# A change to a kernel

A Trainium2 kernel in raw Bass. Each change is traced through the code before it is run; then its result is given, and at the end why.

## The inputs

From the reference program:

~~~python
D_MODEL = 1024
BATCH = 1
SEQ = 1024
DEPTH = 1
PLE_DIM = 256
N_HEADS = 16
N_KV_HEADS = 2
HEAD_DIM = 64
GROUP = N_HEADS // N_KV_HEADS
ATTN_WIDTH = N_HEADS * HEAD_DIM
KV_WIDTH = N_KV_HEADS * HEAD_DIM
CONV_WIDTH = D_MODEL
CONV_KERNEL = 31
WINDOW = 128
BLOCK = 128
ROPE_DIM = HEAD_DIM // 4
ROPE_THETA = 500000.0
N_BRANCH = 2
EPS = 1e-6
MAX_POS_OFFSET = 1024
COL_SIZES = (CONV_WIDTH, CONV_WIDTH, CONV_WIDTH,
             ATTN_WIDTH, KV_WIDTH, KV_WIDTH, ATTN_WIDTH,
             D_MODEL, D_MODEL)
IN_WIDTH = sum(COL_SIZES)
kernel_name = "hybrid_conformer_conv_swa_sink_gated_merge"
_drawn_inputs = setup_inputs
def setup_inputs(seed: int = 0) -> dict:
    key = jax.random.key(seed)
    ks = jax.random.split(key, 20)
    f32 = jnp.float32
    x = jax.random.normal(ks[0], (BATCH, SEQ, D_MODEL), f32)
    p = jax.random.normal(ks[1], (DEPTH, BATCH, SEQ, PLE_DIM), f32)
    offsets = jax.random.randint(ks[2], (BATCH, 1), 0, MAX_POS_OFFSET, dtype=jnp.int32)
    positions = offsets + jnp.arange(SEQ, dtype=jnp.int32)[None, :]
    w_in = jax.random.normal(ks[3], (DEPTH, D_MODEL, IN_WIDTH), f32) * D_MODEL ** -0.5
    ln_pre = 1.0 + 0.05 * jax.random.normal(ks[4], (DEPTH, D_MODEL), f32)
    ln_post = 1.0 + 0.05 * jax.random.normal(ks[5], (DEPTH, D_MODEL), f32)
    w_dw = jax.random.normal(ks[6], (DEPTH, CONV_KERNEL, CONV_WIDTH), f32) * CONV_KERNEL ** -0.5
    b_dw = 0.02 * jax.random.normal(ks[7], (DEPTH, CONV_WIDTH), f32)
    conv_ln_g = 1.0 + 0.05 * jax.random.normal(ks[8], (DEPTH, CONV_WIDTH), f32)
    conv_ln_b = 0.02 * jax.random.normal(ks[9], (DEPTH, CONV_WIDTH), f32)
    w_pw = jax.random.normal(ks[10], (DEPTH, CONV_WIDTH, CONV_WIDTH), f32) * CONV_WIDTH ** -0.5
    sinks = 0.5 * jax.random.normal(ks[11], (DEPTH, N_HEADS), f32)
    w_br_conv = jax.random.normal(ks[12], (DEPTH, CONV_WIDTH, D_MODEL), f32) * CONV_WIDTH ** -0.5
    w_br_attn = jax.random.normal(ks[13], (DEPTH, ATTN_WIDTH, D_MODEL), f32) * ATTN_WIDTH ** -0.5
    w_out = jax.random.normal(ks[14], (DEPTH, D_MODEL, D_MODEL), f32) * D_MODEL ** -0.5
    w_ple_gate = jax.random.normal(ks[15], (DEPTH, D_MODEL, D_MODEL), f32) * D_MODEL ** -0.5
    w_ple_proj = jax.random.normal(ks[16], (DEPTH, PLE_DIM, D_MODEL), f32) * PLE_DIM ** -0.5
    return {"x": x, "p": p, "positions": positions, "w_in": w_in, "ln_pre": ln_pre,
            "ln_post": ln_post, "w_dw": w_dw, "b_dw": b_dw, "conv_ln_g": conv_ln_g,
            "conv_ln_b": conv_ln_b, "w_pw": w_pw, "sinks": sinks, "w_br_conv": w_br_conv,
            "w_br_attn": w_br_attn, "w_out": w_out, "w_ple_gate": w_ple_gate,
            "w_ple_proj": w_ple_proj}
def setup_inputs(seed=0):
    import zlib
    import numpy as np
    out = dict(_drawn_inputs(seed))
    spreads = {}
    factors = {'conv_ln_b': 4.323, 'sinks': 8.0}
    for name, (base, spread) in spreads.items():
        noise = np.random.default_rng([zlib.crc32(name.encode()), seed]).standard_normal(out[name].shape)
        drawn = base * np.exp(spread * noise) if base else spread * noise
        out[name] = __import__('jax').numpy.asarray(drawn.astype(out[name].dtype))
    for name, factor in factors.items():
        out[name] = (out[name] * factor).astype(out[name].dtype)
    return out
~~~

## The kernel

This version passes the check below. Parts that the changes do not touch are left out, as marked.

~~~python
from contextlib import ExitStack
import concourse.bass as bass
from concourse import mybir
F32 = mybir.dt.float32
F32R = mybir.dt.float32r
I32 = mybir.dt.int32
U32 = mybir.dt.uint32
ALU = mybir.AluOpType
ACT = mybir.ActivationFunctionType
AX_X = mybir.AxisListType.X
P = 128
D = 1024
S = 1024
KT = D // P
HALF = 512
PLE_KT = 2
TAPS = 31
PAD = TAPS - 1
HEADS = 16
NB = S // P
HD = 64
EPS = 1e-6
SCALE = HD ** -0.5
ROT = 16
FIRST_COLS = 2 * 128
NEG = -3.0e38
MAGIC = 12582912.0
TWO_PI = (6.28125, 0.0019350051879882812, 3.0199159819567e-07)
A0 = 0
K_TILE, V_TILE = 32, 33
Q0 = 34
C0 = 42
# ... lines 33 to 36 left out
H0 = 82
I0 = 98
TILES = 114
WTILES = 98
PLE_STEPS = 2
FIRST = PLE_KT * P
COL = {name: 8 * j for j, name in enumerate(("ln_pre", "ln_post", "ln_g", "ln_b", "b_dw"))}
COL_TAPS = 40
COL_INV = COL_TAPS + KT * TAPS
COL_SGN = COL_INV + 1
NCOL = COL_SGN + 1
def build(nc, dram):
    with ExitStack() as ctx:
        def sem(name):
            return ctx.enter_context(nc.semaphore(name))
        KB = 1024
        start = (nc.sbuf_base + 31) // 32 * 32
        RA, RB, RC, RD, RE = (start + 32 * KB * j for j in range(5))
        W = start + 160 * KB
        G = W + 24 * KB
        def at(name, shape, dt, offset):
            return nc.alloc_sbuf_tensor_at(name, [P] + shape, dt, offset=offset)
# ... lines 59 to 62 left out
        qo = at("qo", [KT, S], F32, RD)
        p_raw = at("p_raw", [PLE_KT, S], F32, RD)
        p_hi = at("p_hi", [PLE_KT, S], F32R, RD + 8 * KB)
        p_lo = at("p_lo", [PLE_KT, S], F32R, RD + 16 * KB)
        u_size = (4 * (PAD + S) + 31) // 32 * 32
        u = [at(f"u{j}", [PAD + S], F32, RD + 32 * KB - u_size * (2 - j)) for j in range(2)]
        kdup = at("kdup", [2, S], F32, RE)
        vkeys = at("vkeys", [NB, P], F32, RE + 8 * KB)
        cos_t = at("cos_t", [S], F32, RE + 12 * KB)
        sin_t = at("sin_t", [S], F32, RE + 16 * KB)
        rtmp = at("rtmp", [S], F32, RE + 20 * KB)
        v_t = at("v_t", [S], F32, RE + 24 * KB)
        k_raw = at("k_raw", [S], F32, RE + 28 * KB)
        probs = [at(f"probs{g}", [HEADS // 2, P], F32, RE + KB * (24, 28)[g]) for g in range(2)]
        packs = [at(f"pack{n}", [S], F32, (RE + 24 * KB, RE + 24 * KB, G + 12 * KB)[n]) for n in range(3)]
        pt_all = at("pt_all", [2, HALF], F32, RE + 16 * KB)
        pt_prev = at("pt_prev", [2, HALF], F32, RE + 20 * KB)
        vstep = at("vstep", [NB - 1, P], F32, RE + 12 * KB)
        o_hi = at("o_hi", [KT, S], F32R, RE)
        o_lo = at("o_lo", [KT, S], F32R, RD)
        merged = at("merged", [KT, S], F32, RA)
        c_hi = at("c_hi", [KT, S], F32R, RB)
        c_lo = at("c_lo", [KT, S], F32R, RC)
        y_hi = at("y_hi", [KT, S], F32R, RE)
        y_lo = at("y_lo", [KT, S], F32R, RD)
        m_hi = at("m_hi", [KT, S], F32R, RB)
        m_lo = at("m_lo", [KT, S], F32R, RA)
# ... lines 90 to 102 left out
        work = at("work", [S], F32, G + 12 * KB)
# ... lines 104 to 119 left out
        psg = ctx.enter_context(nc.psum_tensor("psg", [P, 2, S], F32))
        psb = ctx.enter_context(nc.psum_tensor("psb", [P, 4, HALF], F32))
# ... lines 122 to 134 left out
        ps_free = [sem("ps_free0"), sem("ps_free1")]
# ... lines 136 to 139 left out
        vec = sem("vec")
# ... lines 141 to 156 left out
        full_ready = sem("full_ready")
        hi_ready = sem("hi_ready")
        lo_ready = sem("lo_ready")
        conv_done = sem("conv_done")
        csum_done = sem("csum_done")
        x_again = [sem(f"x_again{n}") for n in range(4)]
        ple_loaded = sem("ple_loaded")
        vstep_ready = sem("vstep_ready")
        half_done = sem("half_done")
        half_free = sem("half_free")
        mean_done = sem("mean_done")
        centred = sem("centred")
        packed = [sem(f"packed{n}") for n in range(3)]
        unpacked = [sem(f"unpacked{n}") for n in range(4)]
        rope_done = sem("rope_done")
        k_dup = sem("k_dup")
        v_turned = sem("v_turned")
        v_ready = sem("v_ready")
        scores_done = sem("scores_done")
        cur_copied = sem("cur_copied")
        prev_used = sem("prev_used")
        max_ready = sem("max_ready")
        exp_done = sem("exp_done")
        probs_ready = sem("probs_ready")
        turned = sem("turned")
        pt_masked = sem("pt_masked")
# ... lines 183 to 190 left out
        XT, PT, WALL, COLS, CONST, POS, SINKS, OUT = (dram[n] for n in (
            "xT", "pT", "weights", "cols", "masks", "positions", "sinks_b", "outT"))
        GATES, PLE = dram["gates"], dram["ple"]
        banks01 = psb[:, 0:2, :].rearrange("p b s -> p (b s)")
        def score_banks(jp):
            return psb[:, 2 * jp:2 * jp + 2, :].rearrange("p b (h k) -> p (b h) k", h=2)
        turn_bank, out_bank = psg[:, 1, 0:HALF], psg[:, 1, HALF:S]
        def four(g, jp):
            return slice(8 * g + 4 * jp, 8 * g + 4 * jp + 4)
        def col(name, k):
            return cols[:, k + COL[name]:k + COL[name] + 1]
        class Chain:
            def __init__(self, eng, s):
                self.eng, self.s, self.base, self.n = eng, s, 0, 0
            def step(self, ins):
                ins.then_inc(self.s, 1)
                self.n += 1
            def wait(self):
                self.eng.wait_ge(self.s, self.base + self.n)
            def enter(self, i, per, first=0):
                self.before, self.per = self.base + self.n, per
                self.base, self.n = (i - first) * per + self.before, 0
            def leave(self, times):
                assert self.n == self.per, (self.n, self.per)
                self.base, self.n = self.before + self.per * times, 0
        def pack_of(j):
            return (0, j + 1) if j < 3 else (1, j - 3) if j < 6 else (2, j - 6)
        def ple_slot(t):
            return (0, 1, None, 0, 1, None, 0, 1)[t]
        def x1_beside(m):
            return ((), (0, 1), (2,), (3,), (4,), (5,), (6,), (7,))[m]
        def early_gates(m):
            return (2 * m, 2 * m + 1) if m < KT // 2 else ()
        def norm_beside(m):
            return ((0,), (1, 2), (3,), (4, 5), (6,), (7,), (), ())[m]
        block = ctx.enter_context(nc.Block())
        @block.sync
        def _(sp):
            def load_weights(step, slot, need=None):
                if need is not None:
                    sp.wait_ge(w_lo_ready, need)
                sp.dma_start(w_raw[:, slot, :], WALL[:, step, :]).then_inc(w_loaded[slot], 16)
# ... lines 233 to 246 left out
            sp.dma_start(k_raw[:].bitcast(I32), POS).then_inc(pos_loaded, 16)
            with sp.Fori(0, Q0 // 2 + 1) as i:
                for j in range(2):
                    load_weights(i * 2 + (PLE_STEPS + j), j, i * 2 + (j + 1))
            def load_tile(t):
                load_weights(t + PLE_STEPS, t % 2, t + 1)
            def pack(j):
                n, c = pack_of(j)
                sp.wait_ge(ps_free[j % 2], (Q0 + j) // 2 + 5)
                for par in range(2):
                    sp.dma_start(packs[n][32 * c + 16 * par:32 * c + 16 * par + ROT, :],
                                 qo[par * HD:par * HD + ROT, j, :]).then_inc(packed[n], 16)
            def unpack(n, part, columns):
                sp.wait_ge(rope_done, part + 1)
                for j in range(KT):
                    c = pack_of(j)[1]
                    for par in range(2 if pack_of(j)[0] == n else 0):
                        sp.dma_start(qo[par * HD:par * HD + ROT, j, columns],
                                     packs[n][32 * c + 16 * par:32 * c + 16 * par + ROT, columns]).then_inc(unpacked[part], 16)
            sp.wait_ge(ps_free[0], K_TILE // 2 + 5)
            for g in range(2):
                for half in range(2):
                    sp.dma_start(kdup[half * HD + ROT:(half + 1) * HD, g, :],
                                 k_raw[g * HD + ROT:(g + 1) * HD, :]).then_inc(k_dup, 16)
            load_tile(Q0 + 2)
            load_tile(Q0 + 3)
            sp.wait_ge(v_turned, 1)
            for g in range(2):
                sp.dma_start(packs[0][ROT * g:ROT * g + ROT, :], k_raw[g * HD:g * HD + ROT, :]).then_inc(packed[0], 16)
            for j in range(3):
                pack(j)
                load_tile(Q0 + 4 + j)
            unpack(0, 0, slice(0, S))
            for g in range(2):
                for half in range(2):
                    sp.dma_start(kdup[half * HD:half * HD + ROT, g, :], packs[0][ROT * g:ROT * g + ROT, :]).then_inc(k_dup, 16)
            sp.wait_ge(unpacked[0], 96)
            sp.wait_ge(k_dup, 128)
            for j in range(3, 6):
                pack(j)
                load_tile(Q0 + 4 + j)
            unpack(1, 1, slice(0, S))
            pack(6)
            load_tile(C0 + 2)
            pack(7)
            unpack(2, 2, slice(0, FIRST_COLS))
            unpack(2, 3, slice(FIRST_COLS, S))
            load_tile(C0 + 3)
            with sp.Fori(C0 // 2 + 2, H0 // 2) as i:
                for j in range(2):
                    load_weights(i * 2 + (PLE_STEPS + j), j, i * 2 + (j + 1))
            for first, tiles in ((H0, H0), (H0 + KT, H0), (I0, H0 + KT), (I0 + KT, H0 + KT)):
                with sp.Fori(0, KT // 2) as i:
                    for j in range(2):
                        load_weights(i * 2 + (tiles + PLE_STEPS + j), j, i * 2 + (first + j + 1))
            def store(h, m):
                sp.wait_ge(out_ready[h], m + 1)
                sp.dma_start(OUT[:, m, h * HALF:(h + 1) * HALF],
                             result[:, m, h * HALF:(h + 1) * HALF]).then_inc(stored, 16)
            for m in range(KT):
                for early in early_gates(m):
# ... lines 308 to 311 left out
        def _(pe):
# ... lines 313 to 342 left out
            def tile(a2, j, rhs_hi, rhs_lo, ready=None, halves=(0, 1), beside=None):
                pe.wait_ge(w_lo_ready, a2 * 2 + (j + PLE_STEPS + 1))
                pe.wait_ge(ps_free[j], a2 + 4)
                product(j, rhs_hi, rhs_lo, ready, wslot=j, halves=halves, beside=beside)
            def pairs(first, last, rhs_hi, rhs_lo, ready=None, halves=(0, 1)):
                with pe.Fori(first // 2, last // 2) as i:
                    tile(i, 0, rhs_hi, rhs_lo, ready, halves)
                    tile(i, 1, rhs_hi, rhs_lo, None, halves)
# ... lines 351 to 365 left out
            def norm_pair(first, rhs_hi, rhs_lo, ready, half, n):
                blocks = (range(NB // 2), range(NB // 2, NB))[n - 3]
                def sum_squares(k):
                    if k == 4:
                        mean_square(sq_used, (n - 1) * KT, blocks)
                def roots(k):
                    if k == 1:
                        broadcast(n, (n - 3,))
                tile(first // 2, 0, rhs_hi, rhs_lo, ready, (half,), sum_squares)
                tile(first // 2, 1, rhs_hi, rhs_lo, None, (half,), roots)
            def mean_square(ready, count, blocks=range(NB), bank=2):
                pe.wait_ge(ready, count)
                for c in blocks:
                    mm = nc.tensor.matmul(psb[:, bank, c:c + 1], sums[:, c * P:(c + 1) * P], ones[:, 0:1],
                                          start=True, stop=True)
                mm.then_inc(msq_done, 1)
            def broadcast(n, banks=(0, 1), source=diag):
                pe.wait_ge(diag_ready, n)
                dg = source[:].rearrange("p c q -> p (c q)")
                for h, bank in enumerate(banks):
                    mm = nc.tensor.matmul(psb[:, bank, :], ones[:], dg[:, h * HALF:(h + 1) * HALF], start=True, stop=True)
                mm.then_inc(bcast_done, 1)
# ... lines 388 to 425 left out
            def turn_values(k):
                if k != 1:
                    return
                pe.wait_ge(ps_free[1], 4 + V_TILE // 2 + 1)
                for c in range(NB):
                    mm = nc.tensor.transpose(psb[:, 2 + c // 4, (c % 4) * P:(c % 4 + 1) * P], v_t[:, c * P:(c + 1) * P], ident[:])
                mm.then_inc(v_turned, 1)
            tile(Q0 // 2, 0, h_hi, h_lo)
            tile(Q0 // 2, 1, h_hi, h_lo, beside=turn_values)
            pairs(Q0 + 2, C0, h_hi, h_lo)
            def scores(p, jp):
                n, g = divmod(p, 2)
                i = 2 * p + jp
                if p == 0 and jp == 0:
                    pe.wait_ge(k_dup, 128)
                    pe.wait_ge(unpacked[0], 96)
                    pe.wait_ge(unpacked[1], 96)
                if p == 1 and jp == 0:
                    pe.wait_ge(unpacked[2], 64)
                if p == 5 and jp == 0:
                    pe.wait_ge(unpacked[3], 64)
                if i == 0:
                    pe.wait_ge(v_ready, 1)
                if i >= 2:
                    pe.wait_ge(prev_used, i - 1)
                for j2 in range(2):
                    for par in range(2):
                        rows = slice(par * HD, par * HD + HD)
                        lo = P if n == 0 else 0
                        mm = nc.tensor.matmul(psb[:, 2 * jp + par, j2 * 2 * P + lo:(j2 + 1) * 2 * P],
                                              qo[rows, 4 * g + 2 * jp + j2, n * P:(n + 1) * P],
                                              kdup[rows, g, n * P - P + lo:(n + 1) * P], start=True, stop=True)
                mm.then_inc(scores_done, 1)
            def turn(p, jp):
                n, g = divmod(p, 2)
                i = 2 * p + jp
                pe.wait_ge(probs_ready, i + 1)
                if i == 0:
                    pe.wait_ge(ps_free[1], C0 // 2 + 4)
                else:
                    pe.wait_ge(pt_copied, i)
                for h in range(4):
                    mm = nc.tensor.transpose(turn_bank[:, h * P:(h + 1) * P], probs[g][:, 4 * jp + h, :], ident[:])
                mm.then_inc(turned, 1)
            def outputs(p, jp):
# ... lines 471 to 484 left out
                for par in range(2 if n > 0 else 0):
                    nc.tensor.matmul(out_bank[par * HD:(par + 1) * HD, jp * 2 * P:(jp + 1) * 2 * P], vstep[:, n - 1, gs],
                                     pt_prev[:, i % 2, par * 2 * P:(par + 1) * 2 * P], start=False,
                                     stop=True).then_inc(pv_done, 1)
            def attention(p):
                n, h = divmod(p, 2)
# ... lines 491 to 499 left out
                if n == 0:
                    pe.wait_ge(ps_free[0], C0 // 2 + 4)
                elif h == 0:
                    pe.wait_ge(half_free, n)
# ... lines 504 to 516 left out
            def attention_end(k):
                if k in (1, 3):
                    turn(2 * NB - 1, k // 3)
                elif k == 6:
                    outputs(2 * NB - 1, 0)
                    outputs(2 * NB - 1, 1)
            def conv_mean(k):
                if k != 1:
                    return
                pe.wait_ge(csum_done, KT + 1)
                for h in range(2):
                    mm = nc.tensor.matmul(psb[:, h, :], ones[:], sums[:, h * HALF:(h + 1) * HALF], start=True, stop=True)
                mm.then_inc(mean_done, 1)
# ... lines 530 to 551 left out
        def _(pool):
# ... lines 553 to 555 left out
            pool.wait_ge(init_done, 1)
            own.wait()
            own.step(nc.gpsimd.tensor_tensor(rstd[:], ones[:, 0:NB], expo[:], ALU.pow))
            def rsqrt(n, c=slice(0, NB)):
                pool.wait_ge(msq_ready, n)
                own.wait()
                nc.gpsimd.tensor_tensor(rstd[:, c], mean_sq[:, c], expo[:, c], ALU.pow).then_inc(rstd_ready, 1)
            rsqrt(1)
            nc.gpsimd.memset(sums[:], 0.0).then_inc(csum_done, 1)
            pool.wait_ge(sin_ready, 1)
            own.step(nc.gpsimd.tensor_tensor(cos_t[:], v_t[:], v_t[:], ALU.mult))
            own.wait()
            nc.gpsimd.tensor_scalar(cos_t[:], cos_t[:], -2.0, 1.0, ALU.mult, ALU.add).then_inc(trig_ready, 1)
            nc.gpsimd.tensor_scalar(sin_t[:], sin_t[:], cols[:, COL_SGN:COL_SGN + 1], None, ALU.mult).then_inc(trig_ready, 1)
            pool.wait_ge(mean_done, 1)
            nc.gpsimd.memset(sums[:], 0.0).then_inc(var_summed, 1)
# ... lines 572 to 575 left out
        def _(act):
            def settled():
                act.nop(nofuse=True)
            def high(a2, j):
                act.wait_ge(w_loaded[j % 2], (a2 + j // 2) * 16 + 32)
                act.wait_ge(tile_done, a2 * 2 + (j + KT - 1))
                nc.scalar.activation(w_hi[:, j % 2, :], w_raw[:, j % 2, :], ACT.Copy).then_inc(w_hi_ready, 1)
            def product_done(a2, j):
                act.wait_ge(tile_done, a2 * 2 + (j + KT + 1))
            def read_out(a2, j):
                act.wait_ge(ps_free[j], a2 + 5)
            def split_high(dst, k, src, scale=1.0):
                settled()
                nc.scalar.activation(dst[:, k, :], src, ACT.Copy, scale=scale).then_inc(hi_ready, 1)
            def spill(dst, slot):
                act.dma_start(dst, ring[:, slot, :]).then_inc(spilled[slot], 16)
# ... lines 592 to 599 left out
            def read_ple(t):
                slot = ple_slot(t)
                src = psb[:, 2:4, :].rearrange("p b s -> p (b s)") if slot is None else psg[:, slot, :]
                freed = ple_free if slot is None else ps_free[slot]
                act.wait_ge(tile_done, t + 1)
                nc.scalar.activation(ple_out[:, t, :], src, ACT.Copy).then_inc(freed, 2 if t >= KT - 2 else 1)
            def spill_ple(t):
                slot = ple_slot(t)
                freed = ple_free if slot is None else ps_free[slot]
                act.wait_ge(freed, (1, 1, 1, 2, 2, 2, 4, 4)[t])
                act.dma_start(PLE[:, t, :], ple_out[:, t, :]).then_inc(ple_spilled[t], 16)
            def square_x(k):
                act.wait_ge(x_loaded[k], 16)
                if k >= 2:
                    act.wait_ge(sq_used, k - 1)
                nc.scalar.activation(squares[k % 2][:], conv[:, k, :], ACT.Square).then_inc(sq_ready, 1)
            def first_high(j, done):
                act.wait_ge(w_loaded[j], 32)
                act.wait_ge(tile_done, done)
                nc.scalar.activation(w_hi[:, j, :], w_raw[:, j, :], ACT.Copy).then_inc(w_hi_ready, 1)
            def h_high(k):
                act.wait_ge(full_ready, k + 1)
                split_high(h_hi, k, conv[:, k, :])
# ... lines 623 to 671 left out
            nc.scalar.activation(sin_t[:], cos_t[:], ACT.Sin)
            nc.scalar.activation(v_t[:], cos_t[:], ACT.Sin, scale=0.5).then_inc(sin_ready, 1)
            with act.Fori(1, KT) as i:
                glu_and_merge(i)
# ... lines 676 to 681 left out
            def query_pair(i, conv_over=False):
                for j in range(2):
                    high(i + Q0 // 2, j + 1)
                    product_done(i + Q0 // 2, j)
                    if conv_over:
                        act.wait_ge(conv_done, KT + 1)
                    settled()
                    nc.scalar.activation(qo[:, i * 2 + j, :], psg[:, j, :], ACT.Copy).then_inc(ps_free[j], 1)
            query_pair(0)
            act.wait_ge(v_turned, 1)
# ... lines 692 to 696 left out
            def copy_scores(p, jp):
                n, g = divmod(p, 2)
                i = 2 * p + jp
                act.wait_ge(scores_done, i + 1)
                if n > 0:
                    act.wait_ge(turned, i - 3)
                nc.scalar.activation(probs[g][:, 4 * jp:4 * jp + 4, :], score_banks(jp)[:, :, P:], ACT.Copy).then_inc(cur_copied, 1)
            def copy_turned(p, jp):
                i = 2 * p + jp
                act.wait_ge(turned, i + 1)
                if i >= 2:
                    act.wait_ge(pv_done, 2 * (i - 1))
                nc.scalar.activation(pt_all[:, i % 2, :], turn_bank, ACT.Copy).then_inc(pt_copied, 1)
            def exps(p):
                g = p % 2
                act.wait_ge(max_ready, p + 1)
                for h in range(8):
                    head = slice(8 * g + h, 8 * g + h + 1)
                    nc.scalar.activation(probs[g][:, h, :], probs[g][:, h, :], ACT.Exp, bias=nmax[:, head], scale=SCALE,
                                         accum_out=denom[:, head])
                g8 = slice(8 * g, 8 * g + 8)
                nc.scalar.activation(esink[:, g8], esink[:, g8], ACT.Exp).then_inc(exp_done, 1)
            def copy_outputs(p):
                n, g = divmod(p, 2)
                act.wait_ge(pv_done, 4 * (p + 1))
                nc.scalar.activation(qo[:, 4 * g:4 * g + 4, n * P:(n + 1) * P],
                                     out_bank.rearrange("p (m q) -> p m q", m=4), ACT.Copy).then_inc(o_ready, 1)
            def gate_half(p):
                n, h = divmod(p, 2)
                half = slice(h * HALF, (h + 1) * HALF)
                if h == 0:
                    act.wait_ge(half_done, n + 1)
                    if n > 0:
                        act.wait_ge(half_free, n)
                else:
                    product_done((C0 + n) // 2, n % 2)
                    if n > 0:
                        act.wait_ge(ps_free[(n - 1) % 2], (C0 + n - 1) // 2 + 5)
                nc.scalar.activation(tanh_t[:, half], psg[:, 0, half], ACT.Tanh, scale=0.5).then_inc(tanh_ready, 1)
            def spill_gate(n):
                read_out((C0 + n) // 2, n % 2)
                spill(GATES[:, n + KT, :], n % 2)
            def next_high(p):
                n, h = divmod(p, 2)
                if h == 1:
                    high((C0 + n) // 2, n % 2 + 2)
# ... lines 743 to 769 left out
            def square_conv(c):
                act.wait_ge(centred, c + 1)
                if c >= 2:
                    act.wait_ge(var_summed, c)
                nc.scalar.activation(ring[:, c % 2, :], conv[:, c, :], ACT.Square).then_inc(sq_made, 1)
# ... lines 775 to 785 left out
            def load_gate(r, slot, a2):
                act.wait_ge(ps_free[slot], a2 + 4)
                act.dma_start(ring[:, slot, :], GATES[:, r, :]).then_inc(gate_loaded[slot], 16)
            def norm_tanh(k):
                act.wait_ge(ln_scaled, k + 1)
                if k >= 2:
                    act.wait_ge(ln_full, k - 1)
                nc.scalar.activation((tanh_t, work)[k % 2][:], conv[:, k, :], ACT.Tanh, bias=half_b[:, k:k + 1],
                                     scale=half_g[:, k:k + 1]).then_inc(ln_tanh, 1)
            def c_high(k):
                act.wait_ge(ln_full, k + 1)
                split_high(c_hi, k, conv[:, k, :], 0.5)
# ... lines 798 to 826 left out
            def x_back(h, k):
                act.dma_start(x_ring[:, k % 4, :], XT[:, k, h * HALF:(h + 1) * HALF]).then_inc(x_again[k % 4], 16)
            for k in range(4):
                x_back(0, k)
            def w_out_tile(a2, j, m, h):
                half = slice(h * HALF, (h + 1) * HALF)
                product_done(a2, j)
                settled()
                nc.scalar.activation(wout[:, m, half], psg[:, j, half], ACT.Copy)
                act.wait_ge(sq_used, m + (h + 1) * KT)
                nc.scalar.activation(square[:], psg[:, j, half], ACT.Square).then_inc(ps_free[j], 1)
                high(a2, j + 2)
            def x1_high(h, k):
                half = slice(h * HALF, (h + 1) * HALF)
                act.wait_ge(full_ready, (3 + h) * KT + k + 1)
                nc.scalar.activation(x1_hi[:, k, half], wout[:, k, half], ACT.Copy).then_inc(hi_ready, 1)
                if (h, k) < (1, KT - 4):
                    x_back(h + (k + 4) // KT, (k + 4) % KT)
            def gate_tile(a2, j, m, h, more=True):
                half = slice(h * HALF, (h + 1) * HALF)
                product_done(a2, j)
                nc.scalar.activation(result[:, m, half], psg[:, j, half], ACT.Tanh, scale=0.5).then_inc(ps_free[j], 1)
                if more:
                    high(a2, j + 2)
# ... lines 851 to 870 left out
        def _(dve):
            own = Chain(dve, vec)
            stt = nc.vector.scalar_tensor_tensor
            def product_done(a2, j):
                dve.wait_ge(tile_done, a2 * 2 + (j + KT + 1))
            def low(step, slot):
                dve.wait_ge(w_hi_ready, step + 1)
                nc.vector.tensor_tensor(w_lo[:, slot, :], w_raw[:, slot, :], w_hi[:, slot, :].bitcast(F32),
                                        ALU.subtract).then_inc(w_lo_ready, 1)
            def tile_low(t):
                low(t + PLE_STEPS, t % 2)
            def split_low(dst, hi, k, src, count, scale=1.0):
                dve.wait_ge(hi_ready, count)
                stt(dst[:, k, :], src, scale, hi[:, k, :].bitcast(F32), ALU.mult, ALU.subtract).then_inc(lo_ready, 1)
            def variance(n, c=slice(0, NB), bank=2):
                dve.wait_ge(msq_done, n)
                nc.vector.tensor_scalar(mean_sq[:, c], psb[:, bank, c], 1.0 / D, EPS, ALU.mult, ALU.add).then_inc(msq_ready, 1)
            def diagonal(n, c=slice(0, NB), into=diag):
                k = c.stop - c.start
                dve.wait_ge(rstd_ready, n)
                nc.vector.tensor_tensor(into[:, 0:k, :], ident[:].rearrange("p (a q) -> p a q", a=1).to_broadcast([P, k, P]),
                                        rstd[:, c].rearrange("p (c a) -> p c a", a=1).to_broadcast([P, k, P]),
                                        ALU.mult).then_inc(diag_ready, 1)
# ... lines 894 to 902 left out
            for k in range(KT):
# ... lines 904 to 907 left out
                else:
                    dve.wait_ge(sq_used, k)
                    nc.vector.tensor_tensor(sums[:], sums[:], sq[:], ALU.add).then_inc(sq_used, 1)
                if k == 3:
                    dve.wait_ge(w_loaded[1], 16)
# ... lines 913 to 932 left out
            own.step(nc.vector.tensor_copy(v_t[:], k_raw[:].bitcast(I32)))
            own.wait()
            own.step(nc.vector.tensor_scalar(cos_t[:], v_t[:], cols[:, COL_INV:COL_INV + 1], None, ALU.mult))
            own.wait()
            own.step(nc.vector.tensor_scalar(sin_t[:], cos_t[:], 0.15915494309189535, MAGIC, ALU.mult, ALU.add))
            own.wait()
            own.step(nc.vector.tensor_scalar(sin_t[:], sin_t[:], MAGIC, None, ALU.subtract))
            tile_low(2)
            for part in TWO_PI:
                own.wait()
                own.step(stt(cos_t[:], sin_t[:], -part, cos_t[:], ALU.mult, ALU.add))
            own.wait()
            nc.vector.tensor_scalar(cos_t[:], cos_t[:], 3.1415925, -3.1415925, ALU.min, ALU.max).then_inc(ang_ready, 1)
            dve.wait_ge(tile_done, KT)
            nc.vector.memset(u[0][:, 0:PAD], 0.0)
            nc.vector.memset(u[1][:, 0:PAD], 0.0).then_inc(conv_done, 1)
            def conv_input(i):
                product_done(i * 2, 1)
                dve.wait_ge(ps_free[0], i * 2 + 5)
                if i >= 2:
                    dve.wait_ge(conv_done, i)
                stt(u[i % 2][:, PAD:], tanh_t[:], 1.0, psg[:, 1, :], ALU.add, ALU.mult).then_inc(ps_free[1], 1)
            def add_to_mean(i):
                dve.wait_ge(conv_done, i + 2)
                dve.wait_ge(csum_done, i + 1)
                nc.vector.tensor_tensor(sums[:], sums[:], conv[:, i, :], ALU.add).then_inc(csum_done, 1)
            def conv_steps():
                for i in range(KT):
                    def tap(j):
                        return cols[:, COL_TAPS + i * TAPS + j:COL_TAPS + i * TAPS + j + 1]
# ... lines 963 to 972 left out
                    for j in range(2, TAPS):
# ... lines 974 to 976 left out
                        yield
                    own.wait()
                    nc.vector.tensor_tensor(acc, acc, work[:], ALU.add).then_inc(conv_done, 1)
                    yield
                add_to_mean(KT - 1)
            steps = conv_steps()
            def taps(n):
                for _ in range(n):
                    next(steps, None)
            for t in range(2, Q0 - 1):
# ... lines 987 to 989 left out
                taps(7 if t % 2 == 0 else 8)
            swap = [p ^ 8 for p in range(32)]
            def rope(n, rows, columns, loaded):
                t, rotated = packs[n][0:rows, columns], rtmp[0:rows, columns]
                dve.wait_ge(packed[n], loaded)
                dve.wait_ge(trig_ready, 2)
                dve.nop(nofuse=True)
                own.step(nc.vector.stream_shuffle(rotated, t, swap))
                own.wait()
                own.step(nc.vector.tensor_tensor(rotated, rotated, sin_t[0:rows, columns], ALU.mult))
                own.step(nc.vector.tensor_tensor(t, t, cos_t[0:rows, columns], ALU.mult))
                own.wait()
                nc.vector.tensor_tensor(t, t, rotated, ALU.add).then_inc(rope_done, 1)
            tile_low(Q0)
            taps(7)
            for j in range(KT):
                tile_low(Q0 + 1 + j)
                taps(7 if j < 2 else 40)
                if j == 3:
                    rope(0, P, slice(0, S), 128)
                if j == 6:
                    rope(1, 96, slice(0, S), 96)
            dve.wait_ge(masks_loaded, 48)
            def heads(ap, n):
                return ap.rearrange("p (a q) -> p a q", a=1).to_broadcast([P, n, P])
            def maxima(p, jp):
                n, g = divmod(p, 2)
                i = 2 * p + jp
                hs = four(g, jp)
                four_probs = probs[g][:, 4 * jp:4 * jp + 4, :]
                dve.wait_ge(cur_copied, i + 1)
                if n == 0:
                    stt(four_probs, heads(upper_q[:], 4), NEG, four_probs, ALU.mult, ALU.add).then_inc(prev_used, 1)
                else:
                    nc.vector.copy_predicated(four_probs, heads(upper_q[:].bitcast(U32), 4),
                                              score_banks(jp)[:, :, 0:P]).then_inc(prev_used, 1)
                dve.wait_ge(prev_used, i + 1)
                own.step(nc.vector.tensor_reduce(smax[:, hs], four_probs, AX_X, ALU.max))
            def with_sinks(p):
                g8 = slice(8 * (p % 2), 8 * (p % 2) + 8)
                own.wait()
                own.step(stt(smax[:, g8], smax[:, g8], SCALE, sinks[:, g8], ALU.mult, ALU.max))
                own.wait()
                own.step(nc.vector.tensor_scalar(nmax[:, g8], smax[:, g8], -1.0, None, ALU.mult))
                own.wait()
                nc.vector.tensor_tensor(esink[:, g8], sinks[:, g8], smax[:, g8], ALU.subtract).then_inc(max_ready, 1)
            def normalise(p):
# ... lines 1037 to 1039 left out
                own.step(nc.vector.tensor_tensor(denom[:, g8], denom[:, g8], esink[:, g8], ALU.add))
                own.wait()
                own.step(nc.vector.reciprocal(rden[:, g8], denom[:, g8]))
                own.wait()
                for jp in range(2):
                    hs = four(g, jp)
# ... lines 1046 to 1049 left out
            def mask_turned(p, jp):
                i = 2 * p + jp
                if p < 2:
                    return
                dve.wait_ge(pt_copied, i + 1)
                dve.wait_ge(pv_done, 2 * (i - 1))
                nc.vector.tensor_tensor(pt_prev[:, i % 2, :].rearrange("p (h q) -> p h q", h=4),
                                        pt_all[:, i % 2, :].rearrange("p (h q) -> p h q", h=4), heads(upper[:], 4),
                                        ALU.mult).then_inc(pt_masked, 1)
            def gate_half(p):
                n, h = divmod(p, 2)
                half = slice(h * HALF, (h + 1) * HALF)
                dve.wait_ge(tanh_ready, p + 1)
                dve.wait_ge(spilled[n % 2], (n // 2) * 16 + 16 * 8)
                stt(ring[:, n % 2, half], tanh_t[:, half], 1.0, psg[:, 0, half], ALU.add, ALU.mult).then_inc(
                    (half_free, ps_free[n % 2])[h], 1)
            def next_low(p):
                n, h = divmod(p, 2)
                if h == 1:
                    tile_low(C0 + n + 2)
            def value_steps():
                dve.wait_ge(v_ready, 1)
                nc.vector.tensor_tensor(vstep[:], vkeys[:, 0:NB - 1, :], vkeys[:, 1:NB, :], ALU.subtract).then_inc(vstep_ready, 1)
            for p in range(2 * NB):
                if p > 0:
                    gate_half(p - 1)
                maxima(p, 0)
                if p == 0:
                    rope(2, 64, slice(0, FIRST_COLS), 64)
                maxima(p, 1)
                with_sinks(p)
                if p == 0:
                    rope(2, 64, slice(FIRST_COLS, S), 64)
                if p == 1:
                    tile_low(C0 + 1)
                if p == 2:
                    value_steps()
                if p > 0:
                    mask_turned(p - 1, 0)
                    next_low(p - 1)
                normalise(p)
                if p > 0:
                    mask_turned(p - 1, 1)
            gate_half(2 * NB - 1)
            next_low(2 * NB - 1)
            mask_turned(2 * NB - 1, 0)
            mask_turned(2 * NB - 1, 1)
            def centre(c):
                dve.wait_ge(mean_done, 1)
                stt(conv[:, c, :], banks01, -1.0 / D, conv[:, c, :], ALU.mult, ALU.add).then_inc(centred, 1)
            def add_to_variance(c):
                dve.wait_ge(sq_made, c + 1)
                dve.wait_ge(var_summed, c + 1)
                nc.vector.tensor_tensor(sums[:], sums[:], ring[:, c % 2, :], ALU.add).then_inc(var_summed, 1)
            own.wait()
            for m in range(KT):
                a2, j = (D0 + m) // 2, m % 2
# ... lines 1107 to 1109 left out
                dve.wait_ge(tanh_ready, m + (2 * KT + 1))
                stt(work[:], tanh_t[:], 1.0, psg[:, j, :], ALU.add, ALU.mult).then_inc(ps_free[j], 1)
                tile_low(D0 + m + 2)
                dve.wait_ge(ps_free[j], a2 + 5)
                nc.vector.tensor_tensor(qo[:, m, :], qo[:, m, :], work[:], ALU.mult).then_inc(full_ready, 1)
                if m < KT // 2:
                    centre(2 * m)
# ... lines 1117 to 1121 left out
            def norm_scale(k):
                dve.wait_ge(bcast_done, 2)
                nc.vector.tensor_tensor(conv[:, k, :], conv[:, k, :], banks01, ALU.mult).then_inc(ln_scaled, 1)
            def norm_finish(k):
                dve.wait_ge(ln_tanh, k + 1)
                own.step(nc.vector.tensor_scalar(conv[:, k, :], conv[:, k, :], col("ln_g", k), col("ln_b", k), ALU.mult, ALU.add))
                own.wait()
                stt(conv[:, k, :], (tanh_t, work)[k % 2][:], 1.0, conv[:, k, :], ALU.add, ALU.mult).then_inc(ln_full, 1)
            def c_low(k):
                split_low(c_lo, c_hi, k, conv[:, k, :], k + (2 * KT + 1), 0.5)
            def gate(a2, j, r):
                product_done(a2, j)
                dve.wait_ge(gate_loaded[j], r * 16)
            for m in range(KT):
# ... lines 1136 to 1145 left out
                gate(a2, j, m // 2 + 1)
                stt(merged[:, m, :], ring[:, j, :], 1.0, psg[:, j, :], ALU.add, ALU.mult).then_inc(ps_free[j], 1)
                tile_low(E0 + m + 2)
            c_low(KT - 1)
            with dve.Fori(0, KT // 2) as i:
                for j in range(2):
                    m = i * 2 + j
                    gate(i + F0 // 2, j, i + 5)
                    dve.wait_ge(lo_ready, m + 3 * KT)
                    nc.vector.tensor_tensor(work[:], psg[:, j, :], ring[:, j, :], ALU.mult).then_inc(ps_free[j], 1)
                    low(i * 2 + (j + F0 + 2 + PLE_STEPS), j)
                    split_low(y_lo, y_hi, m, work[:], m + (3 * KT + 1), 0.5)
            with dve.Fori(0, KT // 2) as i:
                for j in range(2):
                    m = i * 2 + j
                    gate(i + G0 // 2, j, i + 9)
                    dve.wait_ge(full_ready, m + 2 * KT)
                    stt(work[:], ring[:, j, :], 1.0, psg[:, j, :], ALU.add, ALU.mult).then_inc(ps_free[j], 1)
                    dve.wait_ge(ps_free[j], i + (G0 // 2 + 5))
                    nc.vector.tensor_tensor(merged[:, m, :], merged[:, m, :], work[:], ALU.add).then_inc(full_ready, 1)
                    low(i * 2 + (j + G0 + 2 + PLE_STEPS), j)
                    split_low(m_lo, m_hi, m, merged[:, m, :], m + (4 * KT + 1), 0.5)
            own.step(nc.vector.memset(sums[:], 0.0))
            own.wait()
            def add_square(a2, j, m, h):
                half = slice(h * HALF, (h + 1) * HALF)
                dve.wait_ge(ps_free[j], a2 + 5)
                dve.wait_ge(sq_used, m + (h + 1) * KT)
                nc.vector.tensor_tensor(sums[:, half], sums[:, half], square[:], ALU.add).then_inc(sq_used, 1)
            def x1_full(h, k):
                half = slice(h * HALF, (h + 1) * HALF)
                dve.wait_ge(bcast_done, 3 + h)
                own.step(stt(wout[:, k, half], wout[:, k, half], col("ln_post", k), psb[:, h, :], ALU.mult, ALU.mult))
                own.wait()
                dve.wait_ge(x_again[k % 4], 16 * (2 * h + k // 4 + 1))
                nc.vector.tensor_tensor(wout[:, k, half], wout[:, k, half], x_ring[:, k % 4, :], ALU.add).then_inc(full_ready, 1)
            def x1_low(h, k):
                half = slice(h * HALF, (h + 1) * HALF)
                dve.wait_ge(hi_ready, (5 + h) * KT + k + 1)
                nc.vector.tensor_tensor(x1_lo[:, k, half], wout[:, k, half], x1_hi[:, k, half].bitcast(F32),
                                        ALU.subtract).then_inc(lo_ready, 1)
            def some_x1(h, m):
                for k in x1_beside(m):
                    x1_full(h, k)
                for k in x1_beside(m):
                    x1_low(h, k)
            def gate_tiles(h, ms):
                half = slice(h * HALF, (h + 1) * HALF)
                for m in ms:
                    dve.wait_ge(ps_free[m % 2], (I0 + h * KT + m) // 2 + 5)
                    own.step(stt(result[:, m, half], result[:, m, half], 1.0, ple_all[:, m, half], ALU.add, ALU.mult))
                own.wait()
                for m in ms:
                    stt(result[:, m, half], result[:, m, half], 0.5, wout[:, m, half], ALU.mult, ALU.add).then_inc(out_ready[h], 1)
            with dve.Fori(0, KT // 2) as i:
                for j in range(2):
# ... lines 1202 to 1223 left out
SHAPES = {"xT": [P, KT, S], "pT": [P, PLE_KT, S], "weights": [P, PLE_STEPS + WTILES, KT * P], "cols": [P, NCOL],
          "masks": [P, 3, P], "positions": [P, S], "sinks_b": [P, HEADS]}
def kernel(x, p, positions, w_in, ln_pre, ln_post, w_dw, b_dw, conv_ln_g, conv_ln_b,
# ... lines 1227 to 1230 left out
    def k_major(w):
        k, n = w.shape
        return w.reshape(k // P, P, n // P, P).transpose(1, 2, 0, 3).reshape(P, n // P, (k // P) * P)
# ... lines 1234 to 1246 left out
    part, free = np.arange(P)[:, None], np.arange(P)[None, :]
# ... lines 1248 to 1258 left out
    dram = {n: nc.dram_tensor(n, SHAPES[n], mybir.dt.from_np(a.dtype), kind="ExternalInput").ap() for n, a in arrays.items()}
    dram["gates"] = nc.dram_tensor("gates", [P, 3 * KT, S], F32, kind="Internal").ap()
    dram["ple"] = nc.dram_tensor("ple", [P, KT, S], F32, kind="Internal").ap()
    dram["outT"] = nc.dram_tensor("outT", [P, KT, S], F32, kind="ExternalOutput").ap()
# ... lines 1263 to 1267 left out
~~~

## The check

Each version is built for the chip and then run in the instruction-level simulator with its race detector on. The run must end, and the outputs must be finite and agree with the reference within bounds. A version can fail by a data race, a semaphore race, a deadlock, NaN or inf, wrong values, a read of memory that it has not written, or a refusal by the build. The simulator fills memory that was never written with NaN and refuses most reads of bytes that still belong to an earlier tile.

## Change 1, to the kernel above

~~~diff
--- before.py
+++ after.py
@@ -74,7 +74,7 @@
         v_t = at("v_t", [S], F32, RE + 24 * KB)
         k_raw = at("k_raw", [S], F32, RE + 28 * KB)
         probs = [at(f"probs{g}", [HEADS // 2, P], F32, RE + KB * (24, 28)[g]) for g in range(2)]
-        packs = [at(f"pack{n}", [S], F32, (RE + 24 * KB, RE + 24 * KB, G + 12 * KB)[n]) for n in range(3)]
+        packs = [at(f"pack{n}", [S], F32, RE + 24 * KB) for n in range(2)]
         pt_all = at("pt_all", [2, HALF], F32, RE + 16 * KB)
         pt_prev = at("pt_prev", [2, HALF], F32, RE + 20 * KB)
         vstep = at("vstep", [NB - 1, P], F32, RE + 12 * KB)
@@ -166,8 +166,9 @@
         half_free = sem("half_free")
         mean_done = sem("mean_done")
         centred = sem("centred")
-        packed = [sem(f"packed{n}") for n in range(3)]
-        unpacked = [sem(f"unpacked{n}") for n in range(4)]
+        packed = [sem(f"packed{n}") for n in range(2)]
+        unpacked = [sem(f"unpacked{n}") for n in range(2)]
+        last_roped = sem("last_roped")
         rope_done = sem("rope_done")
         k_dup = sem("k_dup")
         v_turned = sem("v_turned")
@@ -214,7 +215,7 @@
                 assert self.n == self.per, (self.n, self.per)
                 self.base, self.n = self.before + self.per * times, 0
         def pack_of(j):
-            return (0, j + 1) if j < 3 else (1, j - 3) if j < 6 else (2, j - 6)
+            return (0, j + 1) if j < 3 else (1, j - 3)
         def ple_slot(t):
             return (0, 1, None, 0, 1, None, 0, 1)[t]
         def x1_beside(m):
@@ -256,13 +257,13 @@
                 for par in range(2):
                     sp.dma_start(packs[n][32 * c + 16 * par:32 * c + 16 * par + ROT, :],
                                  qo[par * HD:par * HD + ROT, j, :]).then_inc(packed[n], 16)
-            def unpack(n, part, columns):
-                sp.wait_ge(rope_done, part + 1)
-                for j in range(KT):
+            def unpack(n):
+                sp.wait_ge(rope_done, n + 1)
+                for j in range(3 * n, 3 * n + 3):
                     c = pack_of(j)[1]
-                    for par in range(2 if pack_of(j)[0] == n else 0):
-                        sp.dma_start(qo[par * HD:par * HD + ROT, j, columns],
-                                     packs[n][32 * c + 16 * par:32 * c + 16 * par + ROT, columns]).then_inc(unpacked[part], 16)
+                    for par in range(2):
+                        sp.dma_start(qo[par * HD:par * HD + ROT, j, :],
+                                     packs[n][32 * c + 16 * par:32 * c + 16 * par + ROT, :]).then_inc(unpacked[n], 16)
             sp.wait_ge(ps_free[0], K_TILE // 2 + 5)
             for g in range(2):
                 for half in range(2):
@@ -276,7 +277,7 @@
             for j in range(3):
                 pack(j)
                 load_tile(Q0 + 4 + j)
-            unpack(0, 0, slice(0, S))
+            unpack(0)
             for g in range(2):
                 for half in range(2):
                     sp.dma_start(kdup[half * HD:half * HD + ROT, g, :], packs[0][ROT * g:ROT * g + ROT, :]).then_inc(k_dup, 16)
@@ -285,14 +286,8 @@
             for j in range(3, 6):
                 pack(j)
                 load_tile(Q0 + 4 + j)
-            unpack(1, 1, slice(0, S))
-            pack(6)
-            load_tile(C0 + 2)
-            pack(7)
-            unpack(2, 2, slice(0, FIRST_COLS))
-            unpack(2, 3, slice(FIRST_COLS, S))
-            load_tile(C0 + 3)
-            with sp.Fori(C0 // 2 + 2, H0 // 2) as i:
+            unpack(1)
+            with sp.Fori(C0 // 2 + 1, H0 // 2) as i:
                 for j in range(2):
                     load_weights(i * 2 + (PLE_STEPS + j), j, i * 2 + (j + 1))
             for first, tiles in ((H0, H0), (H0 + KT, H0), (I0, H0 + KT), (I0 + KT, H0 + KT)):
@@ -441,9 +436,9 @@
                     pe.wait_ge(unpacked[0], 96)
                     pe.wait_ge(unpacked[1], 96)
                 if p == 1 and jp == 0:
-                    pe.wait_ge(unpacked[2], 64)
+                    pe.wait_ge(last_roped, 2)
                 if p == 5 and jp == 0:
-                    pe.wait_ge(unpacked[3], 64)
+                    pe.wait_ge(last_roped, 3)
                 if i == 0:
                     pe.wait_ge(v_ready, 1)
                 if i >= 2:
@@ -1000,6 +995,17 @@
                 own.step(nc.vector.tensor_tensor(t, t, cos_t[0:rows, columns], ALU.mult))
                 own.wait()
                 nc.vector.tensor_tensor(t, t, rotated, ALU.add).then_inc(rope_done, 1)
+            def rope_in_place(j, columns):
+                dve.wait_ge(ps_free[j % 2], (Q0 + j) // 2 + 5)
+                t, rotated, kept = qo[:, j, columns], rtmp[:, columns], work[:, columns]
+                dve.nop(nofuse=True)
+                own.step(nc.vector.stream_shuffle(rotated, t, swap))
+                own.wait()
+                own.step(nc.vector.tensor_tensor(rotated, rotated, sin_t[:, columns], ALU.mult))
+                own.step(nc.vector.tensor_tensor(kept, t, cos_t[:, columns], ALU.mult))
+                own.wait()
+                own.step(nc.vector.tensor_tensor(t[0:ROT], kept[0:ROT], rotated[0:ROT], ALU.add))
+                nc.vector.tensor_tensor(t[HD:HD + ROT], kept[HD:HD + ROT], rotated[HD:HD + ROT], ALU.add).then_inc(last_roped, 1)
             tile_low(Q0)
             taps(7)
             for j in range(KT):
@@ -1009,6 +1015,8 @@
                     rope(0, P, slice(0, S), 128)
                 if j == 6:
                     rope(1, 96, slice(0, S), 96)
+            rope_in_place(KT - 2, slice(0, S))
+            rope_in_place(KT - 1, slice(0, FIRST_COLS))
             dve.wait_ge(masks_loaded, 48)
             def heads(ap, n):
                 return ap.rearrange("p (a q) -> p a q", a=1).to_broadcast([P, n, P])
@@ -1074,12 +1082,10 @@
                 if p > 0:
                     gate_half(p - 1)
                 maxima(p, 0)
-                if p == 0:
-                    rope(2, 64, slice(0, FIRST_COLS), 64)
                 maxima(p, 1)
                 with_sinks(p)
                 if p == 0:
-                    rope(2, 64, slice(FIRST_COLS, S), 64)
+                    rope_in_place(KT - 1, slice(FIRST_COLS, S))
                 if p == 1:
                     tile_low(C0 + 1)
                 if p == 2:
~~~

### Trace

1. The diff, in order.
- `packs` shrinks from three tensors to two, both at `RE + 24 KB`. The old third one, at `G + 12 KB`, is gone.
- `packed` and `unpacked` become two semaphores each, and `last_roped` is new.
- `pack_of` maps only j = 0..5.
- `unpack(n)` moves whole rows of tiles 3n..3n+2.
- SP loses packs 6 and 7, their unpacks and `load_tile(C0 + 2)`, `load_tile(C0 + 3)`. Its `Fori` starts one trip earlier.
- PE waits on `last_roped` 2 at p = 1 and 3 at p = 5.
- DVE gains `rope_in_place`, using `qo`, `rtmp`, `work`, `sin_t`, `cos_t`. It is called for tile 6, for tile 7 columns 0..255, and in p = 0 for tile 7 columns 256..1023. Both `rope(2, ...)` calls go.

2. Is any weight load lost or doubled? The six `load_tile(Q0 + 4 + j)` calls cover t = 38..43. The old explicit loads were 44 and 45, then `Fori` from 23, t = 46. The new `Fori` starts at 42//2 + 1 = 22: step 46, slot 0, need 45. `load_tile(44)` gave step 46, slot 0, need 45. For j = 1 it gives step 47, slot 1, need 46, equal to `load_tile(45)`. The last trip, i = 40, is unchanged. The stream is the same.

3. Counts for packs 0 and 1. `packed[0]` gets 2 × 16 from the keys and 6 × 16 from tiles 0..2: 128, as `rope(0, ..., 128)` expects. `packed[1]` gets 96, as `rope(1, 96, ..., 96)` expects. Each `unpack(n)` issues six DMAs, 96 per semaphore, which PE waits for on both and SP on `unpacked[0]`. `rope_done` reaches 2, and the largest wait is `n + 1` = 2. No removed semaphore is still awaited in the printed lines.

4. Can the new waits deadlock? For j = 6 the wait is `ps_free[0]` >= 40//2 + 5 = 25; for j = 7 it is `ps_free[1]` >= 41//2 + 5 = 25. ACT makes both in `query_pair(3)`. PE needs low weights 40 and 41, supplied by `tile_low` at j = 5 and 6, before these calls. Between its copies ACT calls `high(20, 2)`, weight 42; SP loads that after `pack(4)`, needing `w_lo_ready` 43, which `tile_low(40)` gives. SP's load of 43 needs 44, given by `tile_low(41)` before `rope(1)`. No cycle appears. PE's waits ask for 2 after both early calls and 3 after the p = 0 call; all three are issued before DVE could need p = 1 scores. The next increments to these `ps_free` come from `gate_half`, later on DVE, so other increments do not meet them early.

5. Are the rows right? `pack` puts each 16-row rotary group at 32c + 16par, and `rope` uses the same `cos_t` and `sin_t` for every group. In particular pack 0 uses groups starting at rows 0 and 64. The in-place form uses rows 0..15 and 64..79 with those groups. `p ^ 8` stays in a 16-row group. The other rows yield products in `rtmp` and `work` that no add consumes. Operands of the adds start at partition 0 or 64, matching quadrants, so the hang that the Trainium skill's VectorE page describes for two SBUF inputs in different quadrants does not arise.

6. Is every RAW inside `rope_in_place` waited? The shuffle steps `own`, then `own.wait()`. The sine product and the cosine product both step, then `own.wait()` covers both. Only then do the adds overwrite `t`, so its earlier reads are complete. The first add steps `own`; only the second increments `last_roped`. The Trainium skill's PSUM page calls the VectorE queue strict FIFO and says engine-attached increments fire on completion, so the later add stands for both.

7. Is `qo` written and read by others at the same time? ACT writes tiles 6 and 7 before the `ps_free` increments awaited. SP no longer touches them. At n = 0 and 1, PE reads tile 7 columns 0..255 only, disjoint from the late 256..1023 part. At n = 2, p = 5 waits for 3. `copy_outputs(1)` and `(3)` write columns below 256. `copy_outputs(5)` follows p = 5 scores. It closes.

8. Who else owns `work`? It is at `G + 12 KB`, where the old pack 2 lived during the same period. The taps finish before the loop ends: 232 + 7 + 14 + 240 steps are offered against about 30 per channel. ACT also awaits `conv_done` 9 in the `conv_over` form. `add_to_mean` awaits `conv_done` 9, after the last read of `work`. The next printed user is DVE's own later code.

9. What lies over the tables? `pt_all` covers `sin_t`, and ACT first writes it after `turned`, hence after `probs_ready` from `normalise(0)`. The last in-place call precedes that and awaits its sine product. `vstep` covers `cos_t` and is written at p = 2. `pt_prev` covers `rtmp`, and DVE itself writes it from p = 2 on. `probs[0]` covers the packs, and scores start only after both `unpacked` waits. These close.

10. The successive uses of `rtmp` and `work` need care. After `rope(1)` the final add reads `rtmp`; the tile 6 shuffle overwrites it with no wait on `rope_done`. The tile 7 call likewise overwrites `rtmp[:, 0:256]` after adds still possibly in flight. Formerly SP's `pack(6)` stood behind `rope_done`. These are write-after-read pairs on one engine. FIFO order makes the earlier instruction read first, and the VectorE page says the next op does not start until the pipe empties, with an exception only for a next op that is not held. That page's measured hazard is read-after-write. The passing code does guard some such pairs, for example `dve.wait_ge(lo_ready, m + 3 * KT)` before `work` is rewritten, so the point keeps some risk. The third call uses columns 256..1023, and p = 0 chain waits lie before it: `with_sinks` begins with `own.wait()`.

11. Weighing. Load steps, counts, row layout and cross-engine orders hold. The riskiest access is the shuffle into `rtmp` for tile 7 right after tile 6's adds; queue order on VectorE closes it as a write after a read. The forecast is a pass, with a data race report on that pair as the main alternative.

Verdict before the run: it passes the check (chance of passing: 71 in 100).

### Result

The version failed with a data race.

~~~text
RaceCondition: Single-core race (core 0)
WRITE(rtmp_63) without proper synchronization with prior op READ(rtmp_63) which is DVE instruction #367, but this WRITE is only synchronized with DVE instructions through #366.
Prior Instruction I-5223 : DVE TensorTensor wait:S[vec]>=264 out=[dt.float32@pack1_69_set:[[1024, 96], [1, 1024]]] in=[dt.float32@pack1_69_set:[[1024, 96], [1, 1024]], dt.float32@rtmp_63_set:[[1024, 96], [1, 1024]]] op=AluOpType.add  update:S[rope_done]++1
Current Instruction I-5228 : DVE StreamShuffle out=[dt.float32@rtmp_63_set:[[1024, 128], [1, 1024]]] in=[dt.float32@qo_53_set+6144:[[8192, 128], [1, 1024]]] mask=(8, 9, 10, 11, 12, 13, 14, 15, 0, 1, 2, 3, 4, 5, 6, 7, 24, 25, 26, 27, 28, 29, 30, 31, 16, 17, 18, 19, 20, 21, 22, 23)  update:S[vec]++1
~~~

## Trying a fix

Step 10 found it: instruction #367 is `rope(1)`'s add reading `rtmp`; the tile 6 `stream_shuffle` overwrites `rtmp` with DVE known only through #366. Queue order is insufficient here. Tile 6 must await `rope_done` 2, and tile 7 likewise `last_roped` 1.

~~~diff
--- before.py
+++ after.py
@@ -998,4 +998,5 @@
             def rope_in_place(j, columns):
                 dve.wait_ge(ps_free[j % 2], (Q0 + j) // 2 + 5)
+                dve.wait_ge(*((rope_done, 2) if j == KT - 2 else (last_roped, 1)))
                 t, rotated, kept = qo[:, j, columns], rtmp[:, columns], work[:, columns]
                 dve.nop(nofuse=True)
~~~

Tile 6 now starts after `rope(1)`'s add, and both tile 7 calls start after tile 6's later add, which also protects `work`. Tile 7's two calls use disjoint columns. `rope_done` reaches 2 and `last_roped` reaches 1 from earlier DVE instructions, so neither wait can deadlock. The remaining risk is a second fault hidden by the first, perhaps in left-out users of `work` or in the moved weight loads; a pass is much likelier. Chance of passing: 87 in 100.

The patched version passed the check.

The run confirms the explicit waits, in the simulator only and not on a chip. They cure the fault: each is on a completion, and in-place roping stays. The two branches of the one added line were not tested apart. For the late tile 7 call the wait is redundant, since `own.wait()` in `with_sinks` already covers tile 6's adds. DVE gives up the freedom to start tile 6's shuffle and tile 7's first one before the earlier adds complete.

## Why change 1 failed

The message decides it: for the race detector, queue order alone does not order a read before a later DVE write. Before the change, `rope(2, ...)` waited for `packed[2]`, filled after `unpack(1, 1, ...)` had waited for `rope_done` 2. The Trainium skill's VectorE page measures stale read-after-write; for write-after-read its drain and the PSUM page's FIFO order leave harm on a chip unclear, with `tile_low` between the two.

The trace in hindsight. Step 10 named the exact pair and the lost protection, "Formerly SP's `pack(6)` stood behind `rope_done`", then answered it with "FIFO order makes the earlier instruction read first", though it granted that the point "keeps some risk". It assumed that the checker accepts queue order for a write after a read. The printed code argued otherwise: `dve.wait_ge(lo_ready, m + 3 * KT)` makes DVE wait for its own read of `work` before overwriting it, and step 10 quoted that line. It also missed `tile_low(Q0 + 1 + j)` at j = 7, lying between add and shuffle. Step 11 repeats the false reason, "queue order on VectorE closes it as a write after a read", and places the main risk at tile 7's shuffle, not at the reported pair.

Step 6 checked read-after-write and anti-dependences inside one call only. Between calls, the tile 6 adds' reads of `rtmp` had no wait before tile 7's shuffle, while `work` is rewritten only after the `own.wait()` that follows that shuffle.

Step 9's "DVE itself writes it" is the same weak reason for `pt_prev`; the later completion waits on DVE are what can order it. Step 10 rightly closed the third call: `with_sinks` waits for reductions issued after those adds. Steps 2 and 4, and the 493 steps in step 8, hold.

To carry over. When a change replaces a DMA round trip by work on one engine, list the ordering that the DMA semaphores carried, and check that each reuse of a scratch buffer is ordered after the completion of its last reader, even on the same VectorE queue: by a wait on that reader, on a later VectorE compute instruction, or through another engine's semaphore, or by an explicit drain.
